# A change to a kernel

A Trainium2 kernel in raw Bass. Each change is traced through the code before it is run; then its result is given, and at the end why.

## The inputs

From the reference program:

~~~python
D_MODEL = 1024
BATCH = 1
SEQ = 256
DEPTH = 1
HEAD_DIM = 64
NSA_HEADS = 8
NSA_GROUPS = 2
NSA_REP = NSA_HEADS // NSA_GROUPS
CMP_BLOCK = 32
CMP_STRIDE = 16
CMP_HIDDEN = 256
SEL_BLOCK = 64
SEL_TOPK = 16
NSA_WINDOW = 512
NSA_QBLOCK = 128
SWA_HEADS = 8
SWA_KV_HEADS = 2
SWA_REP = SWA_HEADS // SWA_KV_HEADS
SWA_WINDOW = 128
SWA_QBLOCK = 128
D_FF = 4 * D_MODEL
NUM_BUCKETS = 32
MAX_DISTANCE = 1024
N_BIAS_HEADS = NSA_HEADS + SWA_HEADS
RMS_EPS = 1e-6
NSA_Q_DIM = NSA_HEADS * HEAD_DIM
NSA_KV_DIM = NSA_GROUPS * HEAD_DIM
SWA_Q_DIM = SWA_HEADS * HEAD_DIM
SWA_KV_DIM = SWA_KV_HEADS * HEAD_DIM
IN_SIZES = (NSA_Q_DIM,) + (NSA_KV_DIM,) * 6 + (3 * NSA_HEADS, SWA_Q_DIM, SWA_KV_DIM, SWA_KV_DIM, D_MODEL, D_MODEL)
IN_DIM = int(sum(IN_SIZES))
IN_OFFSETS = tuple(int(o) for o in np.cumsum(IN_SIZES)[:-1])
DEPTH_2 = 2
N_A_LAYERS = DEPTH_2 // 2
N_B_LAYERS = DEPTH_2 - N_A_LAYERS
POOL_WINDOWS = (2, 4, 8, 16)
N_POOL_GROUPS = len(POOL_WINDOWS)
HEAD_DIM_2 = 128
def setup_inputs(seed=0):
    out = dict(first_inputs(seed))
    for name, value in second_inputs(seed + 1).items():
        if name != "x":
            out[name + "_2"] = value
    return out
def setup_inputs(seed=0):
    import zlib
    import numpy as np
    out = dict(_drawn_inputs(seed))
    spreads = {}
    factors = {'attn_sinks': 6.858, 'kv_norm_2': 4.908, 'k_norm_2': 8.0, 'q_norm_2': 8.0}
    for name, (base, spread) in spreads.items():
        noise = np.random.default_rng([zlib.crc32(name.encode()), seed]).standard_normal(out[name].shape)
        drawn = base * np.exp(spread * noise) if base else spread * noise
        out[name] = jnp.asarray(drawn.astype(out[name].dtype))
    for name, factor in factors.items():
        out[name] = (out[name] * factor).astype(out[name].dtype)
    return out
~~~

## The kernel

This version passes the check below. Parts that the changes do not touch are left out, as marked.

~~~python
from contextlib import ExitStack
import math
import numpy as np
import concourse.bass as bass
from concourse import mybir
F32 = mybir.dt.float32
F32R = mybir.dt.float32r
ALU = mybir.AluOpType
ACT = mybir.ActivationFunctionType
AX = mybir.AxisListType
P = 128
T = 256
D = 1024
KT = D // P
HD = 64
# ... lines 16 to 19 left out
SLOT = 2048
NEG = -1.0e30
FLOOR = -1.0e29
EPS = 1e-6
# ... lines 24 to 30 stand in the diff
N_SLOTS = 0
for _n, _w in STAGES:
    START[_n] = N_SLOTS
# ... lines 34 to 49 left out
TWO_LOADS |= {START[name] + at for name in ("ffn0", "ffn1", "ffn2", "ffn3") for at, key in enumerate(FFN_ORDER)
              if key[0] == "g"}
def filled(n):
    return sum(32 if m in TWO_LOADS else 16 for m in range(n % 3, n + 1, 3))
PAIR_MODS = [(0, 1), (2, 3), (4, 5), (6, 7), (18, 19), (8, 17), (9, 10), (11, 12), (13, 14), (15, 16)]
# ... lines 55 to 63 stand in the diff
    JOBS_AT[START["out"] + _m] = (next(_jobs),)
# ... lines 65 to 71 stand in the diff
PIECES_AT = {}
PAIR_SUMMED = {}
def _piece(mod, half, b, col):
    first = mod[0] if half in ("sum", "turn") else mod
    pair = next(p for p, mods in enumerate(PAIR_MODS) if first in mods)
# ... lines 77 to 84 stand in the diff
                        (("ffn0", 5), (((6, 7), "turn", 7, 0),)),
                        ((3, 0), (((18, 19), "sum", 7, 0),)),
                        ((3, 1), (((18, 19), "turn", 7, 0),)),
# ... lines 88 to 113 left out
for _n, _w in (("ident", 128), ("ones", 128), ("causal", 256), ("cmpmask", 32),
               ("cos", 256), ("sin", 256)):
# ... lines 116 to 160 left out
def build(nc, A, cst_dram, onehot_dram, dmask_dram, band_dram, bias_dram, out):
    with ExitStack() as ctx:
        def sb(name, shape, dt=F32):
            return ctx.enter_context(nc.sbuf_tensor(name, shape, dt))
        def sem(name):
            return ctx.enter_context(nc.semaphore(name))
# ... lines 167 to 169 left out
        whi = sb("whi", [P, 3, SLOT], F32R)
        wlo = sb("wlo", [P, 3, SLOT], F32R)
        ada = sb("ada", [P, 2, SLOT])
        acc = sb("acc", [P, 3, SLOT])
        xt = sb("xt", [P, 2, D])
        full = sb("full", [P, KT, T])
        uhi = sb("uhi", [P, KT, T], F32R)
        ulo = sb("ulo", [P, KT, T], F32R)
        wide = sb("wide", [P, 4096])
        arena = sb("arena", [P, 5504])
        mix = sb("mix", [P, 2048])
        hsplit = sb("hsplit", [P, 2048], F32R)
# ... lines 182 to 185 left out
        mods = sb("mods", [P, NMOD, KT])
        scal = sb("scal", [P, 8, KT])
        st = sb("st", [P, 2, 8])
        csilu = sb("csilu", [P, KT])
# ... lines 190 to 196 stand in the diff
        bank = [ctx.enter_context(nc.psum_tensor(f"bank{i}", [P, 512], F32)) for i in range(8)]
        def const(name):
            return cst[:, CST[name][0]:CST[name][1]]
        ident, ones = const("ident"), const("ones")
        SA = {"ffn0": 0, "ffn1": 2, "kv": 3, "ffn2": 4, "moba": 5, "ffn3": 6}
        def cols(buf, a, *dims):
            n = int(np.prod(dims))
            v = buf[:, a:a + n]
            if len(dims) == 2:
                return v.rearrange("p (a b) -> p a b", a=dims[0])
            if len(dims) == 3:
                return v.rearrange("p (a b c) -> p a b c", a=dims[0], b=dims[1])
            return v
# ... lines 210 to 213 left out
        kT = cols(arena, 2048, 3, T)
        vv = cols(arena, 2816, 3, 2, P)
        kvr = cols(arena, 3584, 2, T)
        kvx = cols(arena, 4096, 2, 2, T)
        vcs = arena[0:16, 5120:5248].rearrange("p (g d) -> p g d", g=2)
# ... lines 219 to 226 stand in the diff
        relb = mix[0:32, 1280:1296]
        bvec = mix[0:16, 1600:1984]
        bias_nsa = cols(acc[:, 2, :], 0, NH, T)
        bias_swa = [cols(arena, 3584, 6, T), cols(cst, CST["cos"][0], 2, T)]
# ... lines 231 to 264 left out
        cst_in = sem("cst_in")
# ... lines 266 to 275 left out
        lo_done = sem("lo_done")
        pe_done = sem("pe_done")
# ... lines 278 to 285 left out
        late_done = sem("late_done")
# ... lines 287 to 289 left out
        u_turned = sem("u_turned")
# ... lines 291 to 294 left out
        u2_hi = sem("u2_hi")
        u2_lo = sem("u2_lo")
# ... lines 297 to 307 stand in the diff
        ckv_done = sem("ckv_done")
        bvec_mm = sem("bvec_mm")
# ... lines 310 to 316 stand in the diff
        mix_pre_done = sem("mix_pre_done")
        cs_mm = sem("cs_mm")
# ... lines 319 to 361 left out
        def v8(buf, n):
            return buf[:, ring(n), :].rearrange("p (k c) -> p k c", k=8)
# ... lines 364 to 384 left out
        def late_loads():
            ada_rows = A["ada_b_2"].rearrange("l (r c) -> (l r) c", c=P)
            yield vrows[0:80, 1, :], ada_rows[0:80]
            yield vrows[0:64, 2, :], ada_rows[80:144]
            yield vrows[64:80, 2, :], A["kv_ada_b_2"].rearrange("(r c) -> r c", c=P)
            yield vrows[0:16, 3, :], A["cmp_pos_k"][0].rearrange("(r i) d -> r (i d)", i=2)
            yield vrows[16:32, 3, :], A["cmp_pos_v"][0].rearrange("(r i) d -> r (i d)", i=2)
# ... lines 392 to 398 stand in the diff
        N_CONSTS, N_LATE = len(list(const_loads())), len(list(late_loads()))
        ffn_layer = {"ffn0": (0, 0), "ffn1": (0, 1), "ffn2": (1, 0), "ffn3": (1, 1)}
# ... lines 401 to 409 left out
        G = START["gate"]
# ... lines 411 to 427 left out
        def wait_f(eng, v, t, c):
            if t == 1 and c == 1:
                eng.wait_ge(pe_done, F_END[v])
# ... lines 431 to 433 left out
        def _(sp):
            def slot(n, view, src):
                if before(n):
                    sp.wait_ge(lo_done, before(n))
                sp.dma_start(view(raw, n), src).then_inc(loaded[ring(n)], 16)
                for j in JOBS_AT.get(n, ()):
                    job(j)
            def job(j):
                pair, k = j // KT, j % KT
                rows = slice(k * P, k * P + P)
                if pair == 5:
                    src = A["ada_w_2"][:, rows, 8 * D:9 * D].rearrange("l p c -> p l c")
                elif pair == 4:
                    src = A["kv_ada_w_2"][rows, :].rearrange("p (a c) -> p a c", a=2)
# ... lines 448 to 463 stand in the diff
                else:
# ... lines 465 to 473 stand in the diff
            pair_jobs = PAIR_JOBS
            def up(n):
                s = UP + n
                w = A["w_up_nsa" if n % 2 else "w_up_swa"][0].rearrange("(g t d) c -> g d t c", g=2, d=HD)
                c0 = 512 * (n // 2)
                sp.wait_ge(lo_done, before(s))
                sp.dma_start(v4(raw, s)[0:HD], w[0][:, :, c0:c0 + 512]).then_inc(loaded[ring(s)], 16)
                sp.dma_start(v4(raw, s)[HD:P], w[1][:, :, c0:c0 + 512]).then_inc(loaded[ring(s)], 16)
# ... lines 482 to 503 left out
            def ffn(name):
# ... lines 505 to 507 left out
                for at, (kind, i, q) in enumerate(FFN_ORDER):
# ... lines 509 to 512 left out
                    sp.wait_ge(lo_done, before(n))
# ... lines 514 to 535 left out
            for t in range(2):
                for c in range(2):
                    sp.wait_ge(x_ready, 28 + 2 * t + c + 1)
                    sp.dma_start(out[0, t * P:(t + 1) * P, 512 * c:512 * c + 512],
                                 xt[:, t, 512 * c:512 * c + 512]).then_inc(out_dma, 16)
            sp.wait_ge(out_dma, 64)
        @block.gpsimd
# ... lines 543 to 550 stand in the diff
                           bvec.unsqueeze(1).to_broadcast([16, BIAS_COPIES, 384])).then_inc(bvec_out, 16)
            pool.wait_ge(in_taken, 3)
            for g in range(2):
                src = kvr[g * HD:(g + 1) * HD]
                pool.dma_start(kvx[0:HD, :, g, :], src).then_inc(kvx_in, 16)
                pool.dma_start(kvx[HD:P, :, g, 0:T - 1], src[:, :, 1:T]).then_inc(kvx_in, 16)
# ... lines 557 to 564 left out
            pool.wait_ge(blk_full, 2)
# ... lines 566 to 587 left out
            pool.dma_start(pool_g, A["norm_g_2"][0, 1].partition_broadcast(P)).then_inc(pool_in, 16)
# ... lines 589 to 602 left out
        def _(pe):
            def mm3(o, sh, sl, mh, ml, start, stop, skip=False):
                nc.tensor.matmul(o, sh, mh, start=start, stop=False, skip_group_check=skip)
                nc.tensor.matmul(o, sh, ml, start=False, stop=False, skip_group_check=skip)
                return nc.tensor.matmul(o, sl, mh, start=False, stop=stop, skip_group_check=skip)
            def tokens(t):
                return slice(t * P, (t + 1) * P)
# ... lines 610 to 612 left out
            def partition_sum(r):
                pair, which, mod, half, at, col = PIECES[r]
                pe.wait_ge(ada_used, KT * (pair + 1))
# ... lines 616 to 647 left out
            def turn_u(e, t):
                for c in range(2):
# ... lines 650 to 653 left out
                    ins.then_inc(u_turned, 1)
            def keep_busy(count, o):
                for _ in range(count):
                    nc.tensor.transpose(o[:, 0:P], ident, ident)
            def first_chunk(n, e, o):
                window(e, 0)
                if e == 2:
# ... lines 661 to 666 stand in the diff
                if e in (5, 7):
                    keep_busy(10 if e == 5 else 14, bank[3 if e == 7 else 6])
                for t in range(2):
                    for q in range(2):
                        pe.wait_ge(lo_done, n + q + 1)
# ... lines 672 to 674 left out
                        if t == 1:
                            ins.then_inc(pe_done, 1)
# ... lines 677 to 680 left out
            def u_slot(n, q, o):
                pe.wait_ge(lo_done, n + 1)
                for t in range(2):
                    for k in range(4):
                        ins = u_part(o[t][:], n, 4 * q + k, k, t, q == 0 and k == 0, q == 1 and k == 3)
                ins.then_inc(pe_done, 1)
                piece(n)
# ... lines 688 to 704 left out
            def down_wait(n, p):
                pe.wait_ge(lo_done, n + 1)
# ... lines 707 to 711 left out
            def down(n, p, first=False):
                down_wait(n, p)
                down_half(n, p, 0, first)
                down_half(n, p, 1, first).then_inc(pe_done, 1)
                piece(n)
            def down_last(n, p):
                down_wait(n, p)
                for t in range(2):
                    for c in range(2):
                        down_part(n, p, t, c, False, True).then_inc(pe_done if t and c else f_ready, 1)
                piece(n)
            pe.wait_ge(cst_in, 16)
            keep_busy(20, bank[6])
            pe.wait_ge(mix_pre_in, 16)
            nc.tensor.transpose(bank[7][:, 384:392], vrows[0:8, 0, :], ident[0:8, 0:8]).then_inc(mix_pre_t, 1)
            keep_busy(14, bank[6])
            for c in range(2):
                for t in range(2):
# ... lines 730 to 733 left out
                    ins.then_inc(u_turned, 1)
            pe.wait_ge(consts_in, 16 * (N_CONSTS - 1))
            pe.wait_ge(mix_pre_done, 1)
            nc.tensor.transpose(bank[7][:, 384:384 + NVEC], vrows[0:NVEC, 0, :], ident[0:NVEC, 0:NVEC]).then_inc(vec_t, 1)
            keep_busy(12, bank[6])
            def wide8(n, o, u_at=None):
                pe.wait_ge(lo_done, n + 1)
# ... lines 741 to 746 left out
                ins.then_inc(pe_done, 1)
                piece(n)
            def q_half(n, q, banks):
                pe.wait_ge(lo_done, n + 1)
                wh, wl = v4(whi, n), v4(wlo, n)
# ... lines 752 to 758 left out
                ins.then_inc(pe_done, 1)
            def first_half(q, banks):
                wh, wl = v4(whi, q), v4(wlo, q)
                pe.wait_ge(u_lo, 2 * q + 2)
                for k in range(4):
                    if k == 3:
                        pe.wait_ge(lo_done, q + 1)
                    else:
                        pe.wait_ge(tile_lo, 3 * q + k + 1)
                    for t in range(4):
                        m = slice(t * P, (t + 1) * P)
                        kk = 4 * q + k
# ... lines 771 to 785 stand in the diff
            first_half(1, bank[0:2])
            pe.wait_ge(vec_done, 1)
            pe.wait_ge(late_in, 16 * N_LATE)
            nc.tensor.matmul(bank[7][0:16, 0:384], relb, onehot, start=True, stop=True).then_inc(bvec_mm, 1)
            nc.tensor.transpose(bank[6][:, 128:208], vrows[0:80, 1, :], ident[0:80, 0:80])
            nc.tensor.transpose(bank[6][:, 208:288], vrows[0:80, 2, :], ident[0:80, 0:80])
            nc.tensor.transpose(bank[6][:, 288:320], vrows[0:32, 3, :], ident[0:32, 0:32]).then_inc(late_t, 1)
# ... lines 793 to 831 stand in the diff
                    nc.tensor.matmul(bank[4][g * HD:(g + 1) * HD, 256:256 + NCMP], w2[:, 0, m, :],
                                     h1[:, 0, m, g * NCMP:(g + 1) * NCMP], start=m == 0, stop=m == 1)
# ... lines 834 to 840 left out
            for t in range(4):
                for qt in range(2):
                    c = qt * 64 + t * 16
                    for g in range(2):
                        ins = nc.tensor.matmul(bank[4 + g][:, c:c + NCMP],
                                               qn[g * HD:(g + 1) * HD, t, qt * P:(qt + 1) * P],
                                               kcT[g * HD:(g + 1) * HD, 0:NCMP], start=True, stop=True)
# ... lines 848 to 853 stand in the diff
                    b = [2, 3, 6, 7][h // 2]
# ... lines 855 to 861 stand in the diff
                chunk, k = GATE_PARTS[i, place]
                n = G + 2 * chunk + k // 4
                if k == 0:
                    if chunk == 2:
                        pe.wait_ge(in_taken, 10)
                    else:
                        pe.wait_ge(o_taken, 2)
                if k % 4 == 0:
                    pe.wait_ge(lo_done, n + 1)
                for t in range(2):
                    ins = u_part(bank[(0 if chunk == 2 else 2) + t][:], n, k, k % 4, t, k == 0, k == 7)
                if k % 4 == 3:
                    ins.then_inc(pe_done, 1)
# ... lines 875 to 927 left out
            def first_values(i):
# ... lines 929 to 931 left out
                if 2 * i == NH:
                    pe.wait_ge(in_taken, 11)
# ... lines 934 to 961 left out
            for n in range(4):
                pe.wait_ge(lo_done, UP + n + 1)
                pe.wait_ge(o_lo, 2 if n == 0 else 4)
                if n == 2:
                    pe.wait_ge(in_taken, 12)
# ... lines 967 to 971 left out
                ins.then_inc(pe_done, 1)
# ... lines 973 to 980 left out
            for q in range(4):
                n = START["out"] + q
                pe.wait_ge(lo_done, n + 1)
# ... lines 984 to 1119 left out
            def q_slot(n, o, heads=()):
# ... lines 1121 to 1128 left out
                ins.then_inc(pe_done, 1)
# ... lines 1130 to 1148 left out
            for q in range(4):
                n = START["wo"] + q
                pe.wait_ge(lo_done, n + 1)
# ... lines 1152 to 1157 left out
                ins.then_inc(pe_done, 1)
            ffn("ffn3", 7)
        @block.scalar
        def _(act):
            own = [0]
            def link(ins):
                own[0] += 1
                ins.then_inc(act_own, 1)
                act.wait_ge(act_own, own[0])
            def conv(n):
                if n >= N_SLOTS:
                    return
                act.wait_ge(loaded[ring(n)], filled(n))
                if before(n):
                    act.wait_ge(pe_done, before(n))
                if n in QUERY_SLOTS:
                    for g in range(2):
                        ins = nc.scalar.activation(paired(whi, n, g), grouped(raw, n, g), ACT.Copy)
                else:
                    ins = nc.scalar.activation(whi[:, ring(n), :], raw[:, ring(n), :], ACT.Copy)
                ins.then_inc(hi_done, 1)
            def conv_tiles(n):
                act.wait_ge(loaded[ring(n)], filled(n))
                for k in range(4):
                    nc.scalar.activation(paired_tile(whi, n, k), grouped_tile(raw, n, k),
                                         ACT.Copy).then_inc(hi_done if k == 3 else tile_hi, 1)
# ... lines 1184 to 1211 left out
            def u_high(e, t):
                for c in range(2):
                    act.wait_ge(u_full, 4 * turned(e) + 2 * t + c + 1)
                    s = slice(4 * c, 4 * c + 4)
                    nc.scalar.activation(uhi[:, s, t * P:(t + 1) * P], full[:, s, t * P:(t + 1) * P],
                                         ACT.Copy).then_inc(u_hi, 1)
            def turn(v, n, normed=False, silu=False):
# ... lines 1219 to 1243 left out
            def first_high(c):
                for t in range(2):
                    act.wait_ge(u_full, 2 * c + t + 1)
                    s = slice(4 * c, 4 * c + 4)
                    nc.scalar.activation(uhi[:, s, t * P:(t + 1) * P], full[:, s, t * P:(t + 1) * P],
                                         ACT.Copy).then_inc(u_hi, 1)
            first_high(0)
            conv_tiles(0)
            first_high(1)
            conv_tiles(1)
# ... lines 1254 to 1262 stand in the diff
                    ins = nc.scalar.activation(qn[:, 2 * n:2 * n + 2, :], o[:], ACT.Copy, scale=HD ** -0.5)
                elif n in (3, 4):
# ... lines 1265 to 1273 stand in the diff
                if n in (1, 4):
                    take_in(n - 1)
# ... lines 1276 to 1287 stand in the diff
                    ins = nc.scalar.activation(gates[:, t, 512 * chunk:512 * chunk + 512],
# ... lines 1289 to 1302 stand in the diff
            conv(G + 3)
            take_gates(0)
            conv(G + 4)
# ... lines 1306 to 1309 left out
            for q in range(4):
                nc.scalar.activation(pcT[:, 2 * q:2 * q + 2, :], bank[[2, 3, 6, 7][q]][0:NCMP, :],
                                     ACT.Copy).then_inc(cs_done, 1)
            def o_high(dst, src):
                nc.scalar.activation(dst, src, ACT.Copy).then_inc(o_hi, 1)
# ... lines 1315 to 1326 left out
            def first_copies(i):
                for u in (2 * i, 2 * i + 1):
# ... lines 1329 to 1331 left out
                    nc.scalar.activation(prob1T[u % 2], bank[6 + u % 2][:, 0:384], ACT.Copy).then_inc(s_copied, 1)
            for i in range(NP + 2):
# ... lines 1334 to 1343 left out
                if i == 6:
                    act.wait_ge(s_pv, NH)
                    for q in range(2):
                        nc.scalar.activation(o_swa[:, 2 * q:2 * q + 2, :], bank[2 + q][:], ACT.Copy).then_inc(o_taken, 1)
# ... lines 1348 to 1351 left out
                if i in (11, 12):
                    q = i - 11
                    act.wait_ge(o_taken, 2)
                    act.wait_ge(pe_done, G + 7)
# ... lines 1356 to 1361 left out
            for c in (2, 0, 3, 1):
                act.wait_ge(in_taken, 9 + c)
# ... lines 1364 to 1369 left out
            def y_high(c):
                for q in (2 * c, 2 * c + 1):
                    act.wait_ge(y_turned, q + 1)
                    nc.scalar.activation(uhi[:, 2 * q:2 * q + 2, :], bank[4 + q][:], ACT.Copy).then_inc(y_hi, 1)
            act.wait_ge(pe_done, UP + 3)
# ... lines 1375 to 1377 left out
            act.wait_ge(pe_done, UP + 4)
# ... lines 1379 to 1383 left out
            def h_high(p):
                act.wait_ge(h_turned, p + 1)
                if p >= 2:
                    act.wait_ge(pe_done, PIECE_SLOT[p - 2] + 1)
                nc.scalar.activation(hb(p)[0], bank[6][:], ACT.Copy).then_inc(h_hi, 1)
            def take_hidden(i):
                act.wait_ge(pe_done, START["mlp"] + MLP_AT["g", i, 1] + 1)
# ... lines 1391 to 1406 left out
            def ffn(name):
                b, p0, c0 = START[name], PIECE0[name], CHUNK0[name]
                for at, (kind, i, q) in enumerate(FFN_ORDER[:-2]):
                    if (kind, q) == ("g", 0) and i > 0:
                        h_high(p0 + i - 1)
                    if (kind, q) == ("g", 1):
                        act.wait_ge(pe_done, b + at + 1)
# ... lines 1414 to 1422 left out
            for t in range(2):
# ... lines 1424 to 1429 left out
                for c in range(2):
                    act.wait_ge(u_turned, 12 + 2 * t + c + 1)
# ... lines 1432 to 1565 left out
        def _(dve):
            own = [0]
            def link(ins):
                own[0] += 1
                ins.then_inc(dve_own, 1)
                dve.wait_ge(dve_own, own[0])
# ... lines 1572 to 1583 left out
            def conv(n):
                if n >= N_SLOTS:
                    return
                dve.wait_ge(hi_done, n + 1)
                if n in QUERY_SLOTS:
                    for g in range(2):
                        ins = nc.vector.tensor_tensor(paired(wlo, n, g), grouped(raw, n, g),
                                                      paired(whi, n, g).bitcast(F32), ALU.subtract)
                else:
                    ins = nc.vector.tensor_tensor(wlo[:, ring(n), :], raw[:, ring(n), :],
                                                  whi[:, ring(n), :].bitcast(F32), ALU.subtract)
                ins.then_inc(lo_done, 1)
                for j in JOBS_AT.get(n, ()):
                    job(j)
            def conv_half(n, half):
# ... lines 1599 to 1603 left out
                if half:
                    ins.then_inc(lo_done, 1)
# ... lines 1606 to 1629 left out
            def take_sums(pieces):
                dve.wait_ge(ada_sum, pieces[-1] + 1)
                for r in pieces:
# ... lines 1633 to 1643 left out
                    elif half is None:
                        nc.vector.tensor_tensor(mods[:, m, :], bank[at][:, col:col + KT], adab[:, KT * m:KT * m + KT],
                                                ALU.add).then_inc(mods_done, 1)
                    else:
                        dve.wait_ge(row_in[f"c{m}"], 16)
                        c = crow[ROW_OF[m]][:, 512 * half:512 * half + 512]
                        nc.vector.scalar_tensor_tensor(out=c, in0=bank[at][:], scalar=0.0 if m == 3 else 1.0, in1=c,
                                                       op0=ALU.add, op1=ALU.add).then_inc(mods_done, 1)
# ... lines 1652 to 1670 left out
            def add_x(v, t, c):
# ... lines 1672 to 1676 left out
                nc.vector.tensor_tensor(xt[:, t, s], xt[:, t, s], mix_t[:, t, s], ALU.add).then_inc(x_ready, 1)
# ... lines 1678 to 1689 left out
            def make_full(e, t, g, shift):
                for c in range(2):
                    dve.wait_ge(u_turned, 4 * e + 2 * t + c + 1)
                    affine(full, t, c, g, shift, u_full)
            def u_low(e, t):
                for c in range(2):
                    dve.wait_ge(u_hi, 4 * e + 2 * t + c + 1)
                    s = slice(4 * c, 4 * c + 4)
                    nc.vector.tensor_tensor(ulo[:, s, t * P:(t + 1) * P], full[:, s, t * P:(t + 1) * P],
                                            uhi[:, s, t * P:(t + 1) * P].bitcast(F32), ALU.subtract).then_inc(u_lo, 1)
# ... lines 1700 to 1705 left out
            def turn(v, n, g, shift):
# ... lines 1707 to 1713 left out
                if v != 2:
                    conv(n + 1)
# ... lines 1716 to 1721 stand in the diff
            dve.wait_ge(root0, 1)
            for c in range(2):
# ... lines 1724 to 1726 left out
            def first_full(c):
                for t in range(2):
                    dve.wait_ge(u_turned, 2 * c + t + 1)
# ... lines 1730 to 1734 left out
            def first_low(c):
                for t in range(2):
                    dve.wait_ge(u_hi, 2 * c + t + 1)
                    s = slice(4 * c, 4 * c + 4)
                    nc.vector.tensor_tensor(ulo[:, s, t * P:(t + 1) * P], full[:, s, t * P:(t + 1) * P],
                                            uhi[:, s, t * P:(t + 1) * P].bitcast(F32), ALU.subtract).then_inc(u_lo, 1)
            def conv_tile(n, k):
# ... lines 1742 to 1745 left out
                nc.vector.tensor_tensor(paired_tile(wlo, n, k), grouped_tile(raw, n, k), paired_tile(whi, n, k).bitcast(F32),
                                        ALU.subtract).then_inc(lo_done if k == 3 else tile_lo, 1)
# ... lines 1748 to 1760 left out
            nc.vector.tensor_copy(adab[:], bank[6][:, 128:288])
            nc.vector.tensor_copy(posx[:].rearrange("p a b -> p (a b)"), bank[6][:, 288:320]).then_inc(late_done, 1)
# ... lines 1763 to 1768 stand in the diff
            dve.wait_ge(kvx_in, 64)
            for a in range(2):
                entries = blk[:, a, :].rearrange("p (i g j) -> p i g j", i=16, g=2)
                for g in range(2):
                    tok = kvx[:, a, g, :].rearrange("p (j i r) -> p i j r", i=8, r=2)
                    for s in range(2):
                        ins = nc.vector.tensor_tensor(
# ... lines 1776 to 1787 stand in the diff
            def over_blocks(a):
                return a.unsqueeze(3).to_broadcast([P, 2, 8, NCMP])
# ... lines 1790 to 1801 left out
            nc.vector.tensor_tensor(E, E, over_blocks(S[0]), ALU.subtract).then_inc(cs_dve, 1)
# ... lines 1803 to 1807 left out
            dve.wait_ge(gate_done, 1)
# ... lines 1809 to 1831 left out
            def o_low(q, o):
                s = slice(2 * q, 2 * q + 2)
                nc.vector.tensor_tensor(ulo[:, s, :], o, uhi[:, s, :].bitcast(F32), ALU.subtract).then_inc(o_lo, 1)
            def bank_o(q):
                return bank[q][:].rearrange("p (a b) -> p a b", a=2)
            def first_sums(i):
                for u in (2 * i, 2 * i + 1):
# ... lines 1839 to 1850 left out
                    nc.vector.tensor_tensor_reduce(pr[:, 129:385], bank[4 + u % 2][:, P:384], b, -1.0, least,
                                                   ALU.add, ALU.min, sm[:, 1:2]).then_inc(s_max, 1)
# ... lines 1853 to 1883 left out
            def gated(n, c0, banks):
                dve.wait_ge(pe_done, UP + n + 1)
# ... lines 1886 to 1889 left out
            def y_sum(c):
                dve.wait_ge(y_taken, 2 * c + 2)
                s = gates[:, :, 512 * c:512 * c + 512]
                nc.vector.tensor_tensor(s, s, gates[:, :, D + 512 * c:D + 512 * c + 512], ALU.add).then_inc(y_full, 1)
            def y_low(c):
                for q in (2 * c, 2 * c + 1):
                    dve.wait_ge(y_hi, q + 1)
                    s = slice(2 * q, 2 * q + 2)
                    nc.vector.tensor_tensor(ulo[:, s, :], bank[4 + q][:].rearrange("p (a b) -> p a b", a=2),
                                            uhi[:, s, :].bitcast(F32), ALU.subtract).then_inc(y_lo, 1)
# ... lines 1900 to 2125 left out
~~~

## The check

Each version is built for the chip and then run in the instruction-level simulator with its race detector on. The run must end, and the outputs must be finite and agree with the reference within bounds. A version can fail by a data race, a semaphore race, a deadlock, NaN or inf, wrong values, a read of memory that it has not written, or a refusal by the build. The simulator fills memory that was never written with NaN and refuses most reads of bytes that still belong to an earlier tile.

## Change 1, to the kernel above

~~~diff
--- before.py
+++ after.py
@@ -24,7 +24,7 @@
 NMOD = 20
 MLP_N = FF // 512
 FFN_N = FF2 // 256
-STAGES = (("in", 8), ("cmp", 4), ("gate", 8), ("up", 4), ("out", 4), ("mlp", 4 * MLP_N), ("ffn0", 3 * FFN_N),
+STAGES = (("in", 8), ("gate", 8), ("up", 4), ("out", 4), ("mlp", 4 * MLP_N), ("ffn0", 3 * FFN_N),
           ("pool", 1), ("ffn1", 3 * FFN_N), ("kv", 8), ("ffn2", 3 * FFN_N), ("wq", 4), ("wo", 4),
           ("ffn3", 3 * FFN_N))
 START = {}
@@ -55,9 +55,6 @@
 N_JOBS = 8 * len(PAIR_MODS)
 JOBS_AT = {}
 _jobs = iter(range(N_JOBS))
-for _s, _c in ((START["cmp"] + 2, 1), (START["gate"], 1), (START["gate"] + 2, 1), (START["gate"] + 3, 1),
-               (START["gate"] + 5, 1)):
-    JOBS_AT[_s] = tuple(next(_jobs) for _ in range(_c))
 PAIR_JOBS = [next(_jobs) for _ in range(5)]
 UP_JOB = next(_jobs)
 for _m in range(4):
@@ -65,7 +62,8 @@
     if _m == 1:
         OUT_JOB = next(_jobs)
 for _n in ("mlp", "ffn0", "ffn1", "ffn2"):
-    for _m in list(range(2, 32, 2)) + [31]:
+    _odd = [5, 9, 13, 17, 21, 31] if _n == "mlp" else [31]
+    for _m in sorted(list(range(2, 32, 2)) + _odd):
         JOBS_AT[START[_n] + _m] = (next(_jobs),)
 PIECES = []
 WINDOW = {}
@@ -77,8 +75,11 @@
     PIECES.append((pair, PAIR_MODS[pair].index(first), mod, half, b, col))
     PAIR_SUMMED[pair] = len(PIECES)
 for _where, _pieces in (((1, 0), (((0, 1), "sum", 7, 0),)),
-                        ((1, 1), (((0, 1), "turn", 7, 0), (2, 0, 4, 0), (2, 1, 5, 0), (3, 0, 6, 0))),
-                        (("mlp", 3), ((3, 1, 7, 0),)),
+                        ((1, 1), (((0, 1), "turn", 7, 0),)),
+                        (("mlp", 10), ((2, 0, 7, 0),)),
+                        (("mlp", 12), ((2, 1, 7, 0),)),
+                        (("mlp", 14), ((3, 0, 7, 0),)),
+                        (("mlp", 16), ((3, 1, 7, 0),)),
                         ((2, 0), ((4, 0, 6, 0), (4, 1, 7, 0))),
                         ((2, 1), ((5, 0, 4, 0), (5, 1, 5, 0))),
                         (("ffn0", 3), (((6, 7), "sum", 7, 0),)),
@@ -190,7 +191,8 @@
         eps = sb("eps", [P, 1])
         sinks = sb("sinks", [P, 8])
         gate3 = sb("gate3", [P, 2, 24])
-        wg = sb("wg", [P, KT, 24])
+        wgs = sb("wgs", [P, KT * 24 + 8])
+        four = sb("four", [P, 32])
         h1 = sb("h1", [P, 2, 2, 32])
         kcT = sb("kcT", [P, 16])
         cmpS = sb("cmpS", [P, 3, 16])
@@ -219,8 +221,9 @@
         w2 = cols(arena, 5248, 2, 2, HD)
         cmpE = cols(acc[:, 1, :], 0, 2, 8, 16)
         blk = cols(mix, 0, 2, 480)
-        bparts = [hsplit[:, 0:996], hsplit[:, 996:1992]]
-        hrow = cols(mix, 1024, 2, T)[0:30]
+        wg = cols(wgs, 0, KT, 24)
+        w1s = [[ada[:, 0, :], ada[:, 1, :]], [wide[:, 0:SLOT], wide[:, SLOT:2 * SLOT]]]
+        gate_parts, h_parts = full[:, 0, :], [full[:, 1, :], full[:, 2, :]]
         vrows = cols(mix, 0, 4, P)
         onehot = mix[0:32, 512:896]
         dmask = mix[0:16, 896:1280]
@@ -297,11 +300,14 @@
         in_taken = sem("in_taken")
         kvx_in = sem("kvx_in")
         gate_mm = sem("gate_mm")
+        gate_summed = sem("gate_summed")
+        gate_copied = sem("gate_copied")
+        w1_in = [sem(f"w1_in{a}") for a in range(2)]
+        cmp_mm = sem("cmp_mm")
+        h_copied = sem("h_copied")
+        four_ready = sem("four_ready")
         gate_done = sem("gate_done")
         blk_full = sem("blk_full")
-        blk_hi = sem("blk_hi")
-        blk_lo = sem("blk_lo")
-        gelu_done = sem("gelu_done")
         h1_turned = sem("h1_turned")
         h1_done = sem("h1_done")
         ckv_mm = sem("ckv_mm")
@@ -310,7 +316,6 @@
         bvec_done = sem("bvec_done")
         bvec_out = sem("bvec_out")
         bias_in = sem("bias_in")
-        parts_clear = sem("parts_clear")
         rotary_in = sem("rotary_in")
         mix_pre_in = sem("mix_pre_in")
         mix_pre_t = sem("mix_pre_t")
@@ -392,7 +397,7 @@
             yield relb, A["rel_bias"]
             yield onehot, onehot_dram
             yield dmask, dmask_dram
-            yield wg[:], A["w_in"][0].rearrange("(k p) c -> p k c", p=P)[:, :, 1280:1304]
+            yield wg, A["w_in"][0].rearrange("(k p) c -> p k c", p=P)[:, :, 1280:1304]
             yield w2[:, 0], A["cmp_w2_k"][0].rearrange("(m p) d -> p m d", p=P)
             yield w2[:, 1], A["cmp_w2_v"][0].rearrange("(m p) d -> p m d", p=P)
             yield sinks[:], A["attn_sinks"].partition_broadcast(P).rearrange("p a h -> p (a h)")
@@ -448,16 +453,25 @@
                 else:
                     layer, at = (0, pair) if pair < 4 else (1, pair - 6)
                     src = A["ada_w_2"][layer, rows, 2 * at * D:2 * (at + 1) * D].rearrange("p (a c) -> p a c", a=2)
-                if j >= 2:
+                if j < 2:
+                    sp.wait_ge(cmp_mm, 1)
+                else:
                     sp.wait_ge(ada_used, j - 1)
                 sp.dma_start(ada[:, j % 2, :].rearrange("p (a c) -> p a c", a=2), src).then_inc(ada_loaded[j % 2], 16)
             w_in = A["w_in"][0].rearrange("(k p) c -> p k c", p=P)
             q1, q2_ = 1304, 2072
-            starts = {2: 512, 5: 768, 6: 1024, 7: q1 + 512}
+            starts = {2: 512, 5: 1024, 6: 768, 7: q1 + 512}
             sp.dma_start(ident, cst_dram[:, 0:P]).then_inc(cst_in, 16)
             for t in range(2):
                 sp.dma_start(xt[:, t, :], A["x"][0, t * P:(t + 1) * P, :]).then_inc(x_in[t], 16)
+            w1 = [A[name][0].rearrange("(s k p) c -> s p k c", p=P, k=8) for name in ("cmp_w1_k", "cmp_w1_v")]
             for n in range(8):
+                if n in (5, 7):
+                    a = (n - 5) // 2
+                    if a:
+                        sp.wait_ge(u_turned, 4)
+                    for h in range(2):
+                        sp.dma_start(w1s[a][h].rearrange("p (k c) -> p k c", k=8), w1[a][h]).then_inc(w1_in[a], 16)
                 if n in QUERY_SLOTS:
                     c0, q = QUERY_SLOTS[n]
                     slot(n, v4, w_in[:, 4 * q:4 * q + 4, c0:c0 + 512])
@@ -465,9 +479,6 @@
                     slot(n, v8, w_in[:, :, starts[n]:starts[n] + 256])
                 if n == 2:
                     sp.dma_start(cst[:, P:CST["cos"][0]], cst_dram[:, P:CST["cos"][0]]).then_inc(cst_rest, 16)
-            w1 = [A[name][0].rearrange("(s k p) c -> s p k c", p=P, k=8) for name in ("cmp_w1_k", "cmp_w1_v")]
-            for n in range(4):
-                slot(START["cmp"] + n, v8, w1[n // 2][n % 2])
             for n in range(8):
                 c0 = q2_ + 512 * (n // 2)
                 slot(G + n, v4, w_in[:, 4 * (n % 2):4 * (n % 2) + 4, c0:c0 + 512])
@@ -543,8 +554,6 @@
         def _(pool):
             for dst, src in late_loads():
                 pool.dma_start(dst, src).then_inc(late_in, 16)
-            for a in range(2):
-                nc.gpsimd.memset(bparts[a][:, 960:996].bitcast(F32), 0.0).then_inc(parts_clear, 1)
             pool.wait_ge(bvec_done, 1)
             pool.wait_ge(loaded[ring(6)], filled(6))
             pool.dma_start(bias_dram.rearrange("q h c -> h q c"),
@@ -661,6 +670,8 @@
                     keep_busy(18, bank[5])
                 turn_u(e, 0)
                 window(e, 1)
+                if e == 1:
+                    keep_busy(8, bank[6])
                 if e == 4:
                     pe.wait_ge(x_ready, 16)
                     keep_busy(8, bank[3])
@@ -771,15 +782,24 @@
                         ins = mm3(banks[t // 2][:, (t % 2) * T:(t % 2 + 1) * T], wh[:, k, m], wl[:, k, m], uhi[:, kk, :],
                                   ulo[:, kk, :], kk == 0 and t % 2 == 0, kk == KT - 1, skip=True)
                 ins.then_inc(pe_done, 1)
-            def k_and_v(n):
+            def keys(n):
                 pe.wait_ge(lo_done, n + 1)
                 wh, wl = v8(whi, n), v8(wlo, n)
-                o = bank[n % 6]
                 for k in range(KT):
-                    mm3(o[:, 0:T], wh[:, k, 0:P], wl[:, k, 0:P], uhi[:, k, :], ulo[:, k, :], k == 0, k == KT - 1)
+                    ins = mm3(bank[n % 6][:, 0:T], wh[:, k, 0:P], wl[:, k, 0:P], uhi[:, k, :], ulo[:, k, :], k == 0, k == KT - 1)
+                return ins
+            def values_of_two():
+                wh, wl = (w[:, 0:3:2, :].rearrange("p s (k c) -> p s k c", k=8)[:, :, :, P:2 * P] for w in (whi, wlo))
                 for t in range(2):
                     for k in range(KT):
-                        ins = mm3(o[:, T + t * P:T + (t + 1) * P], uhi[:, k, tokens(t)], ulo[:, k, tokens(t)],
+                        ins = mm3(bank[5 * (1 - t)][:, T:2 * T], uhi[:, k, tokens(t)], ulo[:, k, tokens(t)], wh[:, :, k, :],
+                                  wl[:, :, k, :], k == 0, k == KT - 1)
+                ins.then_inc(pe_done, 2)
+            def values(n):
+                wh, wl = v8(whi, n), v8(wlo, n)
+                for t in range(2):
+                    for k in range(KT):
+                        ins = mm3(bank[n % 6][:, T + t * P:T + (t + 1) * P], uhi[:, k, tokens(t)], ulo[:, k, tokens(t)],
                                   wh[:, k, P:2 * P], wl[:, k, P:2 * P], k == 0, k == KT - 1)
                 ins.then_inc(pe_done, 1)
             first_half(0, bank[0:2])
@@ -793,39 +813,44 @@
             wide8(2, bank[2])
             q_half(3, 0, bank[3:5])
             q_half(4, 1, bank[3:5])
-            for n in (5, 6, 7):
-                pe.wait_ge(in_taken, n - 4)
-                k_and_v(n)
+            pe.wait_ge(in_taken, 1)
+            keys(5)
+            pe.wait_ge(in_taken, 2)
+            keys(6)
+            values_of_two()
+            pe.wait_ge(in_taken, 3)
+            keys(7)
+            values(7)
+            pe.wait_ge(late_done, 1)
+            pe.wait_ge(four_ready, 1)
+            for k in range(KT):
+                c = 32 * (k % 4)
+                ins = nc.tensor.matmul(bank[6][c:c + 32, 0:T], wgs[:, 24 * k:24 * k + 32], full[:, k, :], start=k < 4,
+                                       stop=k >= 4, skip_group_check=True)
+            ins.then_inc(gate_mm, 1)
             pe.wait_ge(in_taken, 6)
-            pe.wait_ge(parts_clear, 2)
-            pe.wait_ge(late_done, 1)
             for a in range(2):
-                pe.wait_ge(blk_lo, a + 1)
+                pe.wait_ge(w1_in[a], 32)
+                pe.wait_ge(blk_full, a + 1)
                 for ii in range(16):
-                    n = START["cmp"] + 2 * a + ii // 8
-                    if ii % 8 == 0:
-                        pe.wait_ge(lo_done, n + 1)
-                    c = 30 * ii
-                    ins = mm3(bank[4 + a][0:HD, 0:T], bparts[a][:, c:c + HD], bparts[a][:, 480 + c:480 + c + HD],
-                              v8(whi, n)[:, ii % 8, :], v8(wlo, n)[:, ii % 8, :], ii == 0, ii == 15)
-                    if ii % 8 == 7:
-                        ins.then_inc(pe_done, 1)
-                    if a == 0 and ii in (1, 3, 5, 6):
-                        t, k0 = ((0, 0), (0, 4), (1, 0), (1, 4))[(1, 3, 5, 6).index(ii)]
-                        for k in range(k0, k0 + 4):
-                            ins = nc.tensor.matmul(bank[6][:, 256 + 24 * t:280 + 24 * t], full[:, k, tokens(t)], wg[:, k, :],
-                                                   start=k == 0, stop=k == KT - 1)
-                        if (t, k0) == (1, 4):
-                            ins.then_inc(gate_mm, 1)
+                    c, at = 32 * (ii % 4), 480 * a + 30 * ii
+                    ins = nc.tensor.matmul(bank[4 + a][c:c + 32, 0:T], mix[:, at:at + 32],
+                                           w1s[a][ii // 8][:, T * (ii % 8):T * (ii % 8 + 1)], start=ii < 4, stop=ii >= 12,
+                                           skip_group_check=True)
+                ins.then_inc(cmp_mm, 1)
+            pe.wait_ge(gate_copied, 1)
+            for t in range(2):
+                ins = nc.tensor.matmul(bank[6][:, 256 + 24 * t:280 + 24 * t], gate_parts[:, tokens(t)], four[:, 0:24],
+                                       start=True, stop=True)
+            ins.then_inc(gate_summed, 1)
+            for a in range(2):
+                pe.wait_ge(h_copied, a + 1)
+                for m in range(2):
+                    ins = nc.tensor.matmul(bank[7][:, 32 * (2 * a + m):32 * (2 * a + m) + 30],
+                                           h_parts[a][:, m * P:(m + 1) * P], four[:, 0:30], start=True, stop=True)
+            ins.then_inc(h1_turned, 1)
             pe.wait_ge(in_taken, 8)
             u_slot(G, 0, bank[0:2])
-            pe.wait_ge(gate_done, 1)
-            for a in range(2):
-                pe.wait_ge(gelu_done, a + 1)
-                for m in range(2):
-                    ins = nc.tensor.transpose(bank[6][:, 32 * (2 * a + m):32 * (2 * a + m) + 30],
-                                              hrow[:, a, m * P:(m + 1) * P], ident[0:30, 0:30])
-            ins.then_inc(h1_turned, 1)
             pe.wait_ge(h1_done, 1)
             for g in range(2):
                 for m in range(2):
@@ -848,6 +873,7 @@
             ins.then_inc(cs_mm, 1)
             pe.wait_ge(in_taken, 9)
             u_slot(G + 2, 0, bank[0:2])
+            u_slot(G + 3, 1, bank[0:2])
             pe.wait_ge(cs_prob, 1)
             for h in range(NH):
                 for qt in range(2):
@@ -855,7 +881,6 @@
                     c = (h % 2) * T + qt * P
                     ins = nc.tensor.transpose(bank[b][0:NCMP, c:c + P], cmpE[:, qt, h, 0:NCMP], ident)
             ins.then_inc(cs_turned, 1)
-            u_slot(G + 3, 1, bank[0:2])
             def gate_part(i, place):
                 if (i, place) not in GATE_PARTS:
                     return
@@ -1254,9 +1279,6 @@
             conv(2)
             act.wait_ge(vec_done, 1)
             nc.scalar.activation(csilu[:], vec[:, VEC["c"]:VEC["c"] + 8], ACT.Silu).then_inc(c_ready, 1)
-            def entries_hi(a):
-                act.wait_ge(blk_full, a + 1)
-                nc.scalar.activation(bparts[a][:, 0:480], blk[:, a, :], ACT.Copy).then_inc(blk_hi, 1)
             def take_in(n):
                 o = bank[n % 6]
                 if n in (0, 1):
@@ -1265,9 +1287,12 @@
                     ins = nc.scalar.activation(qs[:, 2 * n - 6:2 * n - 4, :], o[:], ACT.Copy, scale=HD ** -0.5)
                 elif n == 2:
                     ins = nc.scalar.activation(kvr, o[:], ACT.Copy)
+                elif n == 7:
+                    nc.scalar.activation(kT[:, 2, :], o[:, 0:T], ACT.Copy)
+                    ins = nc.scalar.activation(vv[:, 2, :, :], o[:, T:2 * T], ACT.Copy)
                 else:
-                    nc.scalar.activation(kT[:, n - 5, :], o[:, 0:T], ACT.Copy)
-                    ins = nc.scalar.activation(vv[:, n - 5, :, :], o[:, T:2 * T], ACT.Copy)
+                    nc.scalar.activation(kT[:, 6 - n, :], o[:, 0:T], ACT.Copy)
+                    ins = nc.scalar.activation(vv[:, 0:2, n - 5, :], o[:, T:2 * T].rearrange("p (s d) -> p s d", s=2), ACT.Copy)
                 ins.then_inc(in_taken, 1)
             for n in range(8):
                 act.wait_ge(pe_done, n + 1)
@@ -1276,12 +1301,13 @@
                 if n not in (0, 3):
                     take_in(n)
                 conv(n + 3)
-                if n == 6:
-                    entries_hi(0)
-                    entries_hi(1)
             act.wait_ge(gate_mm, 1)
+            nc.scalar.activation(gate_parts, bank[6][:, 0:T], ACT.Copy).then_inc(gate_copied, 1)
+            for a in range(2):
+                act.wait_ge(cmp_mm, a + 1)
+                nc.scalar.activation(h_parts[a], bank[4 + a][:, 0:T], ACT.Copy).then_inc(h_copied, 1)
+            act.wait_ge(gate_summed, 1)
             nc.scalar.activation(gate3[:], bank[6][:, 256:304], ACT.Sigmoid).then_inc(gate_done, 1)
-            conv(START["cmp"] + 3)
             def take_gates(chunk):
                 act.wait_ge(pe_done, G + 2 * chunk + 2)
                 for t in range(2):
@@ -1289,14 +1315,10 @@
                                                bank[(2 if chunk == 3 else 0) + t][:], ACT.Copy)
                 ins.then_inc(in_taken, 1)
             nc.scalar.preload_act_table_set(GELU)
-            for a in range(2):
-                act.wait_ge(pe_done, START["cmp"] + 2 * a + 2)
-                nc.scalar.activation(hrow[:, a, :], bank[4 + a][0:30, 0:T], ACT.Gelu_apprx_tanh).then_inc(gelu_done, 1)
-                conv(G + a)
-            conv(G + 2)
             act.wait_ge(h1_turned, 1)
             nc.scalar.activation(h1[:].rearrange("p a m c -> p (a m) c")[:, :, 0:30],
-                                 bank[6][:, 0:P].rearrange("p (a c) -> p a c", a=4)[:, :, 0:30], ACT.Copy).then_inc(h1_done, 1)
+                                 bank[7][:, 0:P].rearrange("p (a c) -> p a c", a=4)[:, :, 0:30],
+                                 ACT.Gelu_apprx_tanh).then_inc(h1_done, 1)
             act.wait_ge(ckv_mm, 1)
             nc.scalar.activation(kcT[:, 0:NCMP], bank[4][:, 256:256 + NCMP], ACT.Copy)
             nc.scalar.activation(vcs[0:NCMP, :, :], bank[5][0:NCMP, 256:256 + 2 * HD], ACT.Copy).then_inc(ckv_done, 1)
@@ -1716,6 +1738,7 @@
                 make_full(v, 1, g, shift)
                 u_low(v, 1)
             nc.vector.memset(eps[:], EPS).then_inc(eps_ready, 1)
+            nc.vector.memset(wgs[:, KT * 24:KT * 24 + 8], 0.0)
             dve.wait_ge(mix_pre_t, 1)
             nc.vector.tensor_copy(vec[:, 0:8], bank[7][:, 384:392]).then_inc(mix_pre_done, 1)
             dve.wait_ge(mix_pre_done, 1)
@@ -1763,6 +1786,12 @@
             link(nc.vector.tensor_scalar(sinks[:], sinks[:], -1.0, None, ALU.mult))
             dve.wait_ge(bvec_mm, 1)
             nc.vector.tensor_tensor(bvec, bank[7][0:16, 0:384], dmask, ALU.add).then_inc(bvec_done, 1)
+            dve.wait_ge(bvec_done, 1)
+            link(nc.vector.memset(mix[:, 960:962], 0.0))
+            dve.wait_ge(cst_in, 16)
+            link(nc.vector.tensor_tensor(four[:], ident[:, 0:32], ident[:, 32:64], ALU.add))
+            link(nc.vector.tensor_tensor(four[:], four[:], ident[:, 64:96], ALU.add))
+            nc.vector.tensor_tensor(four[:], four[:], ident[:, 96:P], ALU.add).then_inc(four_ready, 1)
             dve.wait_ge(c_ready, 1)
             for n in range(3, 8):
                 conv(n)
@@ -1776,12 +1805,7 @@
                             entries[:, 8 * s:8 * s + 8, g, :], tok[:, :, s:s + NCMP, 0],
                             posx[:, a, 8 * s:8 * s + 8].unsqueeze(2).to_broadcast([P, 8, NCMP]), ALU.add)
                 ins.then_inc(blk_full, 1)
-            def entries_lo(a):
-                dve.wait_ge(blk_hi, a + 1)
-                nc.vector.tensor_tensor(bparts[a][:, 480:960], blk[:, a, :], bparts[a][:, 0:480].bitcast(F32), ALU.subtract).then_inc(blk_lo, 1)
-            entries_lo(0)
-            entries_lo(1)
-            for n in range(START["cmp"], G + 3):
+            for n in range(G, G + 3):
                 conv(n)
             E = cmpE[:, :, :, 0:NCMP]
             S = [cmpS[:, i, :].rearrange("p (t h) -> p t h", t=2) for i in range(3)]
~~~

### Trace

**Step 1. The hunks in order.**
- STAGES loses the "cmp" stage, so START["gate"] is 8 and every later slot drops by 4 (ring = n % 3 here).
- JOBS_AT loses five early jobs and "mlp" gains five.
- Pieces for mods 2 and 3 move to mlp 10, 12, 14, 16, all on bank 7.
- New SBUF: `wgs` [P,200], `four` [P,32]. `bparts` and `hrow` go. `wg` views `wgs`, `w1s` views `ada` and `wide`, and `gate_parts`/`h_parts` view `full` rows 0 to 2.
- Semaphores: gate_summed, gate_copied, w1_in[2], cmp_mm, h_copied and four_ready are added; blk_hi, blk_lo, gelu_done and parts_clear are removed.
- SP: w1 loads at n = 5 and 7, `starts` 5 and 6 exchanged, jobs 0 and 1 wait `cmp_mm`.
- Pool: memsets removed. PE: keep_busy at e == 1, `keys`, `values_of_two`, `values`, the new gate and compression matmuls, and an earlier u_slot(G+3).
- ACT: new take_in, parts copies, and Gelu moved after the sum. DVE: pad memsets, `four`, entries_lo removed.

**Step 2. Job count.** Do all 80 jobs still have places? Zero early + 5 PAIR_JOBS + 1 UP + 4 out + 1 OUT + 21 in mlp + 3 × 16 = 80. Before it was 5 + 5 + 1 + 4 + 1 + 64 = 80. mlp now carries jobs 11 to 31: slot 8 holds job 15, slot 9 job 16, slot 31 job 31. Pair 1 is complete at mlp 8, before its first piece at mlp 10. Pair 1 starts at OUT_JOB = 8, later than the compression's use of acc[:,1]. The bodies of `piece` and the bank-7 handshake are left out. The counts agree.

**Step 3. Slots 5 and 6.** Slot 5 (ring 2) holds columns 1024.., slot 6 (ring 0) holds 768... Are keys and values assigned correctly? `w[:, 0:3:2, :]` gives s=0 for ring 0 (768) and s=1 for ring 2 (1024). t=0 goes to bank 5 and t=1 to bank 0. take_in(5) writes kT[:,1] and vv[:,0:2,0,:]; take_in(6) writes kT[:,0] and vv[:,0:2,1,:]. Set 0 is 768 and token tile = n-5, so all four land correctly. The values' start clears has_written bits over the bank, but not data, and the key sums there are already finished; the Trainium skill's PSUM page says a first matmul clears bits only.

**Step 4. pe_done around them.** It goes 5 → 7 by `then_inc(pe_done, 2)`. ACT at n=5 waits 6 and at n=6 waits 7, and both are met after all the reads. conv(6) waits 4 and conv(7) waits 5, both issued at n=3 and n=4, before ACT needs 6. keys(6) gets its lo_done 7, so there is no cycle. conv(8) overwrites ring 2 only once the count passes 6. ACT's convs run to G+2 = 10 in the loop, then conv(G+3); DVE runs 3..7 and then G..G+2. These match.

**Step 5. w1 staging.** For a=0 `ada` is filled at n=5, and jobs 0 and 1 wait `cmp_mm` ≥ 1, after PE's last a=0 read. For a=1 `wide` is filled after `sp.wait_ge(u_turned, 4)`. Other uses of `wide` are in left-out lines. Four DMAs use two semaphores, and PE waits the full 32 on each, so no partial count is relied on. Each view is 8 × 256 = 2048 columns, and the source is 2 × 8 × 128 rows.

**Step 6. Gate matmuls.** k=7 reads wgs[168:200], exactly the 200 columns. Columns 192:200 come from the DVE memset, ordered by `four_ready`; the rest come from the late loads, for which PE waited late_in. Column tiles c = 0, 32, 64, 96 each get start at k<4 and stop at k≥4. One bank with different column tiles and all 128 rows is permitted by the PSUM page. `four[p, j]` is 1 where p % 32 == j, so `four[:, 0:24]` drops junk rows 24 to 31. ACT writes full[:,0] after gate_mm, when PE has read all of `full`. Closed.

**Step 7. Compression operand.** `mix[:, at:at + 32]` with at = 480a + 30ii. The entries are 30 wide, so each read takes two more columns.
- a=0, ii=0: 0 to 31; the extra columns are in entry 1 of the same half.
- a=0, ii=7: 210 to 241; also inside half 0.
- a=0, ii=15: 450 to 481. Half 0 ends at 479, because `blk = cols(mix, 0, 2, 480)`. Columns 480 and 481 are blk[:,1,0:2].
- a=1, ii=15: 930 to 961; 960 and 961 are zeroed by the new memset, after bvec_done, so dmask has been read.

Who writes 480 and 481, and is PE ordered after it? DVE's loop writes them in its first a=1 instruction: entries[:, 0:8, g=0, :], i=0, j=0 and 1. That work counts as `blk_full` = 2. PE before the a=0 loop waits `blk_full, a + 1` = 1.

**Step 8. Search for another ordering edge.** PE's earlier waits are lo_done ≤ 8, late_done, four_ready, in_taken ≤ 6 and w1_in[0]. DVE issues conv(7), the source of lo_done 8, before the blk loop, and four_ready is earlier still. in_taken 6 comes from ACT's take_in(5), which depends on pe_done and hi conversions, not on blk. w1_in[0] is a DMA issued before slot 5. `pool.wait_ge(blk_full, 2)` binds only Pool. lo_done of G, which would carry an edge, is waited in u_slot(G), after these matmuls. No printed wait places the a=1 write before the ii=15 read or after it. The removed `blk_lo` handshake with separate `bparts` and their zero pads had kept the halves apart.

**Step 9. Do the extra values matter?** They enter output rows 30 and 31 of the last quadrant, and `four[:, 0:30]` weights those by zero. With finite bytes the numbers are harmless. Before DVE's write, columns 480 and 481 belong to vrows block 3, loaded on rows 0 to 31 only. Other rows may be unwritten, and NaN times zero is NaN. The likely timing has DVE well ahead, since fifteen matmuls precede the read, yet timing is not an order, and the race detector looks for an order.

**Step 10. The rest.** bank[7][:,0:128] receives the hidden parts after PE's bvec and vec uses; late_done comes after DVE's copies, and four_ready follows bvec_done in DVE order. Bank 6 columns 256:304 are written after gate_copied, so ACT's read of bank 6 is over. h_parts copies wait cmp_mm, and u_slot(G) waits in_taken 8. h1 is written after h1_turned. Moving u_slot(G+3) up needs conv(G+3), which needs pe_done 9 from u_slot(G); ACT reaches it after ckv_done, which PE has already fed. No cycle appears.

**Step 11. Weighing.** Slots, counts and layouts hold. The one fault is PE's a=0, ii=15 read of mix columns 480:482 against DVE's write of the a=1 entries, ordered by nothing printed. An unwritten read is a less likely form of the same fault. The forecast is a data race on `mix`.

Verdict before the run: it fails with a data race (chance of passing: 9 in 100).

### Result

The version failed with a data race.

~~~text
RaceCondition: Single-core race (core 0)
READ(mix) without proper synchronization with prior op WRITE(mix) which is DVE instruction #45, but this READ is only synchronized with DVE instructions through #44.
Prior Instruction I-9483 : DVE TensorTensor out=[dt.float32@mix_set+480:[[2048, 128], [30, 8], [1, 15]]] in=[dt.float32@arena_set+4608:[[5504, 128], [2, 8], [16, 15]], dt.float32@posx_set+16:[[32, 128], [1, 8], [0, 15]]] op=AluOpType.add 
Current Instruction I-1332 :  PE Matmult out=[dt.float32@bank4_set+49152:[[512, 32], [1, 256]]] in=[dt.float32@ada_set+3840:[[4096, 128], [1, 256]], dt.float32@mix_set+450:[[2048, 128], [1, 32]]] start_tensor_calc=False stop_tensor_calc=True tile_size=(128, 32) tile_position=(0, 96)  update:S[cmp_mm]++1
~~~

## Trying a fix

Steps 7 and 8 found this fault. The message's PE read of mix at 450, 32 wide, takes columns 480 and 481, which DVE instruction #45 writes from 480 on; `pe.wait_ge(blk_full, a + 1)` covers DVE only through #44. Waiting for 2 covers both halves.

~~~diff
--- before.py
+++ after.py
@@ -832,5 +832,5 @@
             for a in range(2):
                 pe.wait_ge(w1_in[a], 32)
-                pe.wait_ge(blk_full, a + 1)
+                pe.wait_ge(blk_full, 2)
                 for ii in range(16):
                     c, at = 32 * (ii % 4), 480 * a + 30 * ii
~~~

The second increment of `blk_full` sits on the last write of the a=1 entries, so the read at 450 follows every write of columns 480 and 481. The a=1 tail at 960 and 961 is already ordered by `four_ready`. DVE's loop needs only `kvx_in`, never `cmp_mm`, so no cycle arises and no count changes. The remaining risk is a second fault, likely over `wide`, `mix` or bank 7 in left-out lines; it is the smaller weight. Chance of passing: 80 in 100.

The patched version passed the check.

The pass confirms that waiting for both halves removes the reported race; the patched version was not run on a chip. The patch cures the fault and keeps the whole change. It orders more than is needed: a=0's first fifteen matmuls, which read no a=1 column, now also wait for DVE's a=1 adds. A wait for 2 before ii=15 would be narrower; it was not run. DVE's loop also stands behind `conv(3)` to `conv(7)`, which wait for `hi_done`, and some DVE lines before the loop are left out, so the absence of a cycle rests in part on the run having ended.

## Why change 1 failed

A read needs an order, before or after, against each write of any byte it covers, unused columns included. The rule rests on the Trainium skill's architecture overview, which calls unsynced concurrent access a real hazard, and on the checker's message. Before the change, `blk_lo`, `parts_clear` and a separate `bparts` for each half protected the widened reads.

On a chip the engines run unsynchronised, so the race is real. Finite stale bytes would be discarded by the zero weights, while NaN bytes would spread; which bytes lie there was not run.

The trace in hindsight. The forecast was right, and by the real cause. Steps 7 and 8 decided it: the first set the operand's end against the half's end and the wait's count, the second ruled out other printed ordering edges. Step 8's list of PE's earlier waits is incomplete: it omits printed ones such as `vec_done`, `late_in` and `u_lo`. None of these follows DVE's a=1 adds, so its conclusion stands, and the report agrees with it and with step 7.

Step 4 and the end of step 10 rest in part on `before`, whose body is left out. The acc[:,1] remark and the bank-7 handshake of step 2, and the use of `wide` in step 5, also rest on left-out lines. The patched version, which differs from the failing one only in the wait, passed, so the simulator reported no fault there. Step 9's NaN case is another form of the same fault and was not what the check reported.

To carry over. When an operand is widened past its entry, compute the last entry's end column in every part of the buffer and check that each write of the neighbouring bytes is ordered against the read, for instance by the semaphore value that the reader waits for or by a wait of the writer for the read, even if a later zero weight discards them.
